# A change to a kernel

A Trainium2 kernel in raw Bass. Each change is traced through the code before it is run; then its result is given, and at the end why.

## The inputs

From the reference program:

~~~python
D_MODEL = 1024
BATCH = 1
SEQ = 256
DEPTH = 1
SSM_WIDTH = D_MODEL
SSM_GROUP = 16
SSM_GROUPS = SSM_WIDTH // SSM_GROUP
SSM_STATE = 64
SSM_CHUNK = 128
DT_MIN = 1e-3
DT_MAX = 1e-1
HEAD_DIM = 64
HEADS_PER_GROUP = D_MODEL // 128
DILATED_GROUPS = ((128, 1), (512, 4), (2048, 16))
N_DIL = len(DILATED_GROUPS)
ATTN_WIDTH = HEADS_PER_GROUP * HEAD_DIM
QKV_WIDTH = N_DIL * ATTN_WIDTH
ROPE_DIM = HEAD_DIM // 4
ROPE_THETA = 500000.0
Q_BLOCK = 128
NEG_INF = -1e30
EPS = 1e-6
SPLITS = (SSM_WIDTH, SSM_WIDTH, QKV_WIDTH, QKV_WIDTH, QKV_WIDTH, ATTN_WIDTH, D_MODEL, D_MODEL)
IN_WIDTH = sum(SPLITS)
HG_HEADS = 4
HG_DK = 128
HG_DV = 128
HG_WIDTH = HG_HEADS * HG_DK
HG_CHUNK = 64
DA_HEADS = 4
DA_HEAD = 64
DA_VDIM = 2 * DA_HEAD
DA_QK_WIDTH = DA_HEADS * 2 * DA_HEAD
DA_WIDTH = DA_HEADS * DA_VDIM
ROPE_THETA_2 = 10000.0
N_GROUPS = 4
EXPERTS_PER_GROUP = 8
N_EXPERTS = N_GROUPS * EXPERTS_PER_GROUP
TOP_K = 2
D_FF_EXPERT = 512
MOE_BLOCK = 128
def setup_inputs(seed=0):
    out = dict(first_inputs(seed))
    for name, value in second_inputs(seed + 1).items():
        if name != "x":
            out[name + "_2"] = value
    return out
def setup_inputs(seed=0):
    import zlib
    import numpy as np
    out = dict(_drawn_inputs(seed))
    spreads = {}
    factors = {'norm_w': 3.113,
     'lam_re': 200.0,
     'lam_im': 2.731,
     'b_re': 2.885,
     'b_im': 4.164,
     'c_im': 2.961,
     'q_norm_w': 3.795,
     'k_norm_w': 4.434,
     'hg_out_norm_2': 28.88,
     'da_k_norm_2': 15.481,
     'da_out_norm_2': 107.351,
     'b_router_group_2': 29.112,
     'b_router_expert_2': 31.856,
     'norm_mix_2': 2.956,
     'da_q_norm_2': 4.734,
     'norm_moe_2': 7.776}
    for name, (base, spread) in spreads.items():
        noise = np.random.default_rng([zlib.crc32(name.encode()), seed]).standard_normal(out[name].shape)
        drawn = base * np.exp(spread * noise) if base else spread * noise
        out[name] = __import__('jax').numpy.asarray(drawn.astype(out[name].dtype))
    for name, factor in factors.items():
        out[name] = (out[name] * factor).astype(out[name].dtype)
    return out
~~~

## The kernel

This version passes the check below. Parts that the changes do not touch are left out, as marked.

~~~python
import math
from contextlib import ExitStack
import numpy as np
import concourse.bass as bass
from concourse import mybir
F32 = mybir.dt.float32
I32 = mybir.dt.int32
ALU = mybir.AluOpType
ACT = mybir.ActivationFunctionType
AX = mybir.AxisListType
P = 128
T = 256
D = 1024
KD = D // P
TT = T // P
# ... lines 16 to 19 left out
HALF_PI = math.pi / 2
# ... lines 21 to 25 left out
ATT_TOKENS = np.arange(T).reshape(P, 2).T
# ... lines 27 to 33 left out
def constants():
# ... lines 35 to 40 left out
    for i in range(2):
        t, s = ATT_TOKENS[i][:, None], ATT_TOKENS.reshape(1, T)
# ... lines 43 to 65 left out
        self.sem, self.made = sem, 0
# ... lines 67 to 70 left out
def link(eng, ins, sig):
    eng.wait_ge(sig.sem, mark(ins, sig))
# ... lines 73 to 86 left out
    def after_read(self, eng, s):
        eng.wait_ge(self.free[s % self.n], s // self.n + 1)
# ... lines 89 to 104 left out
STEPS = 18
# ... lines 106 to 124 left out
def qk_columns(inputs):
    gains = np.concatenate([inputs["q_norm_w"][0], inputs["k_norm_w"][0]])
    gains = np.concatenate([np.ones((6, 16), np.float32), gains[:, 16:]], 1)
    return np.concatenate([gains, gains], 1).T
def column_layout(inputs):
    return np.concatenate([inputs[name][0].reshape(KD, P).T for name in ("norm_w", "d_skip")], 1)
# ... lines 131 to 161 left out
def build(nc, A, out):
    stack = ExitStack()
    with stack:
# ... lines 165 to 173 left out
        hT = sb("hT", [P, KD, T])
        con = sb("con", [P, NCONST])
        small = sb("small", [P, 1024])
        psum = stack.enter_context(nc.psum_tensor("psum", [P, 8, 512], F32))
        banks = [psum[:, i, :] for i in range(8)]
# ... lines 179 to 184 left out
        def carve(start, sizes):
            got, at = [], start
            for n in sizes:
                got.append(area[:, at:at + n])
                at += n
            assert at <= 18944, at
# ... lines 191 to 232 left out
        work = mem[:, 4 * UNIT:6 * UNIT]
        phase = work[:, 0:1024].rearrange("p (b n) -> p b n", b=2)
        sin_t = work[:, 1024:2048].rearrange("p (b n) -> p b n", b=2)
        cos_t = work[:, 2048:3072].rearrange("p (b n) -> p b n", b=2)
        tmp_a, tmp_b = work[:, 3584:4096], work[:, 4096:4608]
        rot_re, rot_im = work[:, 4608:5120], work[:, 5120:5632]
        scan_re = work[:, 5632:6656].rearrange("p (b n) -> p b n", b=2)
        scan_im = work[:, 6656:7680].rearrange("p (b n) -> p b n", b=2)
        pool_tmp = work[:, 7680:8192]
        uT_, BTr_, BTi_, CTr_, CTi_, fa_, fb_, Hr_, Hi_, ptmp2, qT_, kT_, v_ = carve(
            0, [2048, 1024, 1024, 1024, 1024, 512, 512, 1024, 1024, 512, 3072, 3072, 3072])
        uT = uT_.rearrange("p (j t) -> p j t", j=8)
        BTr, BTi = (b.rearrange("p (j s) -> p j s", j=8) for b in (BTr_, BTi_))
        CTr, CTi = (b.rearrange("p (j s) -> p j s", j=8) for b in (CTr_, CTi_))
        fa, fb = (b.rearrange("p (t n) -> p t n", t=32) for b in (fa_, fb_))
        Hr, Hi = (b.rearrange("p (b n) -> p b n", b=2) for b in (Hr_, Hi_))
        qT, kT = (b.rearrange("p (g h t) -> p g h t", g=3, h=4) for b in (qT_, kT_))
        v_tok = v_.rearrange("p (i g n) -> p i g n", i=2, g=3)
        c_raw = [kT_[:, 0:1024], kT_[:, 1024:2048]]
        c_tmp = [qT_[:, 0:1024], qT_[:, 1024:2048]]
        setup_tmp = v_[:, 0:512].rearrange("p (t n) -> p t n", t=32)
        prm = v_[:, 512:512 + 20 * 32].rearrange("p (a t) -> p a t", a=20)
        (LR, LI, DT, LRDT, LIDT, RN, SN, AB, CS, ABR, ABI, DEN, RDEN, NR, T1, T2, T3, T4, FRE, NFIM) = range(20)
        stag = [xres[:, :, :].rearrange("p i n -> p (i n)")[:, 0:1024], xres[:, :, :].rearrange("p i n -> p (i n)")[:, 1024:2048],
                xn[:, :, :].rearrange("p i n -> p (i n)")[:, 0:1024]]
        sq_tmp = xn[:, 1, :]
        normw = small[:, 0:8]
        dskip = small[:, 8:16]
        ss = small[:, 16:18]
        rstd = small[:, 18:20]
        pst = small[:, 20:148].rearrange("p (a t) -> p a t", a=4)
        mag_c, ang_c, frac_c = (pst[:, a, :] for a in range(3))
        qkw = small[:, 148:244].rearrange("p (c n) -> p c n", c=6)
        rope_tmp = [small[:, 244 + 128 * n:372 + 128 * n] for n in range(2)]
        qk_col = small[:, 632:638]
        rope_by_gain = work[:, 3072:3456].rearrange("p (a c i n) -> p a c i n", a=4, c=6, i=2)
        posi = sb("posi", [P, 2], I32)
        posf = small[:, 532:534]
        ropang = small[:, 534:550].rearrange("p (i n) -> p i n", i=2)
        roprn = small[:, 550:566].rearrange("p (i n) -> p i n", i=2)
        ropsin = small[:, 566:582].rearrange("p (i n) -> p i n", i=2)
        ropcos = small[:, 582:598].rearrange("p (i n) -> p i n", i=2)
        hss = [small[:, 972 + 16 * n:988 + 16 * n] for n in range(3)]
        hrs = [small[:, 646 + 16 * n:662 + 16 * n] for n in range(3)]
        small_diag = v_[:, 2048:2304]
        ropt = small[:, 700:956].rearrange("p (n m) -> p n m", n=2)
        mx = small[:, 640:642]
        sm = small[:, 642:644]
        rs = small[:, 644:646]
        pj = Banks([banks[0], banks[1]], [sem("pj0_full"), sem("pj1_full")], [sem("pj0_free"), sem("pj1_free")])
        tp = Banks([banks[2], banks[3]], [sem("tp0_full"), sem("tp1_full")], [sem("tp0_free"), sem("tp1_free")])
        PJ_U, PJ_QKV, PJ_ATT, PJ_GLU, PJ_ZA, PJ_SO, PJ_AO, PJ_WO, PJ_END1 = (
            0, 8, 34, 50, 58, 62, 66, 70, 74)
        TP_X, TP_QK, TP_ATT, TP_M, TP_END1 = 0, 1, 13, 29, 33
        def att_fill(a):
            return PJ_ATT + min(2 * a + 2, 15)
        def zs_fill(m):
            return PJ_ATT + max(2 * m - 1, 0)
        for name, s in ([(f"u{n}", PJ_U + 4 * n + 3) for n in range(2)]
                        + [(name, PJ_QKV + dense_at(name) + 1) for name in DENSE]
                        + [(f"zs{n}", zs_fill(4 * n + 3)) for n in range(2)]
                        + [(f"glu{n}", PJ_GLU + 4 * n + 3) for n in range(2)]
                        + [(f"so{n}", PJ_SO + 2 * n + 1) for n in range(2)]
                        + [("za", PJ_ZA + 3)]
                        + [("ao", PJ_AO + 3)] + [(f"wo{n}", PJ_WO + 2 * n + 1) for n in range(2)]):
            last_fill[name] = s
        con_in, con2_in, x_in, xT_in, par_in, misc_in, bt_in, ct_in, xre_in, cols_in = (sem(s) for s in (
            "con_in", "con2_in", "x_in", "xT_in", "par_in", "misc_in", "bt_in", "ct_in", "xre_in", "cols_in"))
        act1, dve1, pool1 = Signal(sem("act_step1")), Signal(sem("dve_step1")), Signal(sem("pool_step1"))
        sq_done, var_done, diag_ready, hT_ready = sem("sq_done"), sem("var_done"), sem("diag_ready"), sem("hT_ready")
        dt_ready, decay_in, decay_ready = sem("dt_ready"), sem("decay_in"), sem("decay_ready")
        prm_ready, c_step, c_scaled = sem("prm_ready"), Signal(sem("c_step")), sem("c_scaled")
        phase_ready, trig_ready = Signal(sem("phase_ready")), Signal(sem("trig_ready"))
        bu_full, bu_free = sem("bu_full"), Signal(sem("bu_free"))
        scan_done, state_ready, y_part = Signal(sem("scan_done")), Signal(sem("state_ready")), sem("y_part")
        y_free = Signal(sem("y_free"))
        sq_ready = sem("sq_ready")
        rope_in, rope_ready = sem("rope_in"), sem("rope_ready")
        hrs_ready, qk_ready, tables_ready = sem("hrs_ready"), Signal(sem("qk_ready")), sem("tables_ready")
        y_all = sem("y_all")
        lb2 = small[:, 8:16].rearrange("p (r h) -> p r h", r=2)
        hgain = small[:, 28:156]
        dgain = small[:, 156:284].rearrange("p (c n) -> p c n", c=2)
        ogain = small[:, 284:412]
        lamv = small[:, 412:668].rearrange("p (r n) -> p r n", r=4)
        par2_in = sem("par2_in")
        mixw = small[:, 956:964]
        ssq2, ss2, rstd2 = small[:, 964:968].rearrange("p (c i) -> p c i", c=2), small[:, 968:970], small[:, 970:972]
        mixw_in, sq2_done, ss2_ready, root2_ready = (sem(s) for s in ("mixw_in", "sq2_done", "ss2_ready", "root2_ready"))
        xT2_full, diag2_ready, rows2_full, rows2_ready, hT2_ready = (sem(s) for s in (
            "xT2_full", "diag2_ready", "rows2_full", "rows2_ready", "hT2_ready"))
        diag2, rows2, square2 = work[:, 0:256], work[:, 256:512], work[:, 512:2560]
        PAIRS = 16
        p_sb = [work[:, 1024 * n:1024 * n + 1024].rearrange("p (w n) -> p w n", w=2) for n in range(2)]
        pT = [work[:, 2048 + 1024 * n:3072 + 1024 * n].rearrange("p (w n) -> p w n", w=2) for n in range(2)]
        oT = work[:, 4608:5632].rearrange("p (j t) -> p j t", j=4)
        gate_a = work[:, 5632:6656].rearrange("p (j t) -> p j t", j=4)
        gs_, m_, oaT_, mT_ = carve(2048, [2048, 2048, 1024, 2048])
        ths_, tha_ = ring[:, 3, 0:2048], ring[:, 3, 2048:4096]
        zs2_ = mT_
        gs, mT, zs2 = (b.rearrange("p (j t) -> p j t", j=8) for b in (gs_, mT_, zs2_))
# ... lines 334 to 340 stand in the diff
        s_full, s_free, m_ready, p_ready = sem("s_full"), Signal(sem("s_free")), Signal(sem("m_ready")), sem("p_ready")
        pn_ready = sem("pn_ready")
        gel_in, gel_th, g_ready = sem("gel_in"), sem("gel_th"), sem("g_ready")
        zt_ready, glu_used = sem("zt_ready"), sem("glu_used")
        th_za, oa_ready, m_done, x1_done = sem("th_za"), sem("oa_ready"), sem("m_done"), Signal(sem("x1_done"))
        th_s_ready, th_a_ready = sem("th_s_ready"), sem("th_a_ready")
        ATT_STEPS = HEADS
        def heads_and_tile(a):
            return a // 2, a % 2
        def att_fills(a):
            return range(TP_ATT + 2 * a, TP_ATT + 2 * a + 2)
        scope = ExitStack()
        block = scope.enter_context(nc.Block())
        @block.sync
        def _(sp):
            sp.dma_start(con[:, 0:NCONST1], A["constants"][:, 0:NCONST1]).then_inc(con_in, 16)
            sp.dma_start(xres[:, :, :], A["x"][0].rearrange("(i p) n -> p i n", p=P)).then_inc(x_in, 16)
            sp.dma_start(small[:, 0:16], A["columns"]).then_inc(cols_in, 16)
            sp.dma_start(hT[:, :, :], A["xT"]).then_inc(xT_in, 16)
            sp.dma_start(prm[:, 0:3, :].rearrange("p a t -> p (a t)"), A["ssm_par"]).then_inc(par_in, 16)
            load_unit(sp, 0)
            for n, dst in enumerate((BTr_, BTi_)):
                sp.dma_start(dst, A["ssm_b"][n]).then_inc(bt_in, 16)
            load_unit(sp, 1)
            for n in range(2):
                sp.dma_start(c_raw[n], A["ssm_c"][n]).then_inc(ct_in, 16)
            sp.dma_start(con[:, NCONST1:], A["constants"][:, NCONST1:]).then_inc(con2_in, 16)
            for n in range(2, 2 + len(DENSE) + 2):
                load_unit(sp, n)
            sp.wait_ge(qk_ready.sem, 6)
            for s in range(2):
                tp.after_read(sp, TP_QK + 10 + s)
# ... lines 373 to 376 left out
        def _(pool):
            for c, name in enumerate(("q_norm_w", "k_norm_w")):
                pool.dma_start(qkw[:, 3 * c:3 * c + 3, :], A[name][0, :, 0:16].partition_broadcast(P)).then_inc(misc_in, 16)
            pool.dma_start(qk_col, A["qk_columns"]).then_inc(misc_in, 16)
# ... lines 381 to 393 left out
            for pr in range(PAIRS):
# ... lines 395 to 403 left out
                link(pool, pool.tensor_tensor(Hi[:, b], Hi[:, b], ptmp2, ALU.add), state_ready)
            pool.wait_ge(y_free.sem, 8)
# ... lines 406 to 416 left out
        def _(act):
# ... lines 418 to 420 left out
            act.activation(xn[:, 0, :], xres[:, 0, :], ACT.Square, accum_out=ss[:, 0:1])
            act.activation(xn[:, 1, :], xres[:, 1, :], ACT.Square, accum_out=ss[:, 1:2]).then_inc(sq_done, 1)
            act.wait_ge(sq_done, 1)
            act.activation(rstd, ss, ACT.Sqrt, scale=1.0 / D, bias=eps).then_inc(var_done, 1)
            act.wait_ge(par_in, 16)
            act.activation(prm[:, DT, :], prm[:, DT, :], ACT.Exp).then_inc(dt_ready, 1)
            act.wait_ge(decay_in, 1)
            act.activation(mag_c, prm[:, LRDT, :], ACT.Exp)
            act.activation(prm[:, SN, :], frac_c, ACT.Sin, scale=TURN)
            link(act, act.activation(prm[:, AB, :], frac_c, ACT.Abs), act1)
            act.activation(prm[:, CS, :], prm[:, AB, :], ACT.Sin, scale=-TURN, bias=halfpi).then_inc(decay_ready, 1)
            def take_u(j):
                pj.to_read(act, PJ_U + j)
                pj.emptied(act.activation(uT[:, j, :], pj.tile(j)[:, 0:256], ACT.Copy), PJ_U + j)
            def trig(pr):
                b = pr % 2
                act.wait_ge(phase_ready.sem, pr + 1)
                if pr >= 2:
                    act.wait_ge(state_ready.sem, pr - 1)
                mark(act.activation(sin_t[:, b], phase[:, b], ACT.Abs, bias=quarter_off), act1)
                link(act, act.activation(cos_t[:, b], phase[:, b], ACT.Abs), act1)
                mark(act.activation(sin_t[:, b], sin_t[:, b], ACT.Abs, bias=half_off), act1)
                link(act, act.activation(cos_t[:, b], cos_t[:, b], ACT.Abs, bias=half_off), act1)
                act.activation(sin_t[:, b], sin_t[:, b], ACT.Sin, scale=TURN, bias=halfpi_off)
                link(act, act.activation(cos_t[:, b], cos_t[:, b], ACT.Sin, scale=TURN, bias=halfpi_off), trig_ready)
            for j in range(4):
                take_u(j)
            trig(0)
            for j in range(4, 6):
                take_u(j)
            trig(1)
            for j in range(6, 8):
                take_u(j)
            act.wait_ge(rope_in, 1)
            act.activation(ropsin, ropang, ACT.Sin)
            link(act, act.activation(roprn, ropang, ACT.Abs), act1)
# ... lines 457 to 463 stand in the diff
                    name, i = DENSE[d // 2], d % 2
                    s = PJ_QKV + d
                    pj.to_read(act, s)
                    c = int(name[-1])
                    if name[:-1] in "qk":
                        u = 3 * "qk".index(name[:-1]) + c
                        if u >= 3:
                            for q in range(2):
                                tp.to_read(act, TP_QK + 2 * (u - 3) + q)
                        dst = stag[u % 3][:, 512 * i:512 * i + 512]
                    elif name[:-1] == "v":
                        dst = v_tok[:, i, c, :]
                    else:
                        dst = (th_s if name[:-1] == "rs" else th_a)[:, i, 512 * c:512 * c + 512]
                    pj.emptied(act.activation(dst, pj.tile(s)[:, :], ACT.Copy), s)
                    if name[:-1] in "qk":
                        pj.after_read(act, s)
                        for n in range(8 * i, 8 * i + 8):
                            ins = act.activation(sq_tmp[:, 64 * n:64 * n + 64], stag[u % 3][:, 64 * n:64 * n + 64], ACT.Square,
                                                 accum_out=hss[u % 3][:, n:n + 1])
                        if i == 1:
                            ins.then_inc(sq_ready, 1)
                            act.wait_ge(sq_ready, u + 1)
                            act.activation(hrs[u % 3], hss[u % 3], ACT.Sqrt, scale=1.0 / HD, bias=eps).then_inc(hrs_ready, 1)
                if h >= 5 and h % 2 == 1 and (h - 5) // 2 < 6:
                    w = (h - 5) // 2
                    dst = (qT, kT)[w // 3][:, w % 3]
                    for q in range(2):
                        s = TP_QK + 2 * w + q
# ... lines 493 to 507 stand in the diff
                act.activation(zt[a % 2], pj.tile(zs_fill(a))[:, 0:256], ACT.Tanh, scale=0.5).then_inc(zt_ready, 1)
                if a >= 2:
                    pj.to_read(act, att_fill(a - 2))
                for w, s in enumerate(att_fills(a)):
                    tp.to_read(act, s)
                    tp.emptied(act.activation(pT[a % 2][:, w], tp.tile(s)[:, :], ACT.Copy), s)
            for s in range(2):
                pj.after_read(act, PJ_QKV + 24 + s)
            for i in range(2):
                act.activation(th_s[:, i, :], th_s[:, i, :], ACT.Tanh, scale=0.5).then_inc(th_s_ready, 1)
            for m in range(8):
                s = PJ_GLU + m
                pj.to_read(act, s)
                if m >= 2:
                    act.wait_ge(glu_used, m - 1)
                else:
                    pj.after_read(act, zs_fill(6 + m))
                pj.emptied(act.activation(zt[m % 2], pj.tile(s)[:, 0:256], ACT.Tanh, scale=0.25), s)
            for j in range(4):
                s = PJ_ZA + j
                pj.to_read(act, s)
                act.activation(gate_a[:, j, :], pj.tile(s)[:, 0:256], ACT.Tanh, scale=0.5).then_inc(th_za, 1)
            for i in range(2):
                act.activation(th_a[:, i, :], th_a[:, i, :], ACT.Tanh, scale=0.5).then_inc(th_a_ready, 1)
            act.wait_ge(glu_used, 8)
            for s in range(TP_M, TP_M + 4):
                tp.to_read(act, s)
                n = s - TP_M
                tp.emptied(act.activation(mT_[:, 512 * n:512 * n + 512], tp.tile(s)[:, :], ACT.Copy, scale=1.0 / 16), s)
            act.activation(rstd2, eps.to_broadcast([P, 2]), ACT.Sqrt)
            for n in range(4):
                i, c = n % 2, n // 2
                pj.after_read(act, PJ_WO + n)
                ins = act.activation(square2[:, 512 * n:512 * n + 512], xres[:, i, 512 * c:512 * c + 512], ACT.Square, accum_out=ssq2[:, c, i:i + 1])
                ins.then_inc(sq2_done, 1)
            act.wait_ge(ss2_ready, 1)
            act.activation(rstd2, ss2, ACT.Sqrt, scale=1.0 / D, bias=eps).then_inc(root2_ready, 1)
# ... lines 545 to 547 left out
        def _(pe):
            pe.wait_ge(con_in, 16)
            pe.wait_ge(diag_ready, 1)
            pe.matmul(tp.tile(TP_X)[:, 0:256], C("ones"), small_diag, start=True, stop=True).then_inc(tp.full[TP_X % 2], 1)
            def project_u(n, m):
                w = unit_ready(pe, f"u{n}")
                s = PJ_U + 4 * n + m
                pj.to_fill(pe, s)
                for k in range(KD):
                    if s == 0:
                        pe.wait_ge(hT_ready, k + 1)
                    ins = pe.matmul(pj.tile(s)[:, 0:256], w[:, k, P * m:P * m + P], hT[:, k, :], start=(k == 0), stop=(k == KD - 1))
                pj.filled(ins, s)
            def inputs_of_pair(pr):
                if pr >= 1:
                    pe.wait_ge(bu_free.sem, pr)
                j = pr // 2
                for w in range(2):
                    q = 2 * (pr % 2) + w
                    r = slice(32 * q, 32 * q + 32)
                    for n, BT in enumerate((BTr, BTi)):
                        ins = pe.matmul(banks[4 + w][:, 256 * n:256 * n + 256], BT[r, j, :], uT[r, j, :], start=True, stop=True)
                ins.then_inc(bu_full, 1)
            def outputs_of_pair(pr):
                pe.wait_ge(state_ready.sem, pr + 1)
                j = pr // 2
                if pr % 2 == 0 and j >= 2:
                    pe.wait_ge(y_free.sem, j - 1)
                for w in range(2):
                    q = 2 * (pr % 2) + w
                    dst = banks[6 + j % 2][32 * q:32 * q + 32, 0:256]
                    b, c = pr % 2, slice(256 * w, 256 * w + 256)
# ... lines 580 to 585 stand in the diff
            pj.after_read(pe, PJ_U)
            inputs_of_pair(0)
            for m in range(4):
                project_u(1, m)
                if m == 1:
                    inputs_of_pair(1)
            for s in range(2):
                pj.after_read(pe, PJ_U + 6 + s)
            pe.wait_ge(c_scaled, 1)
# ... lines 595 to 607 stand in the diff
                    pe.wait_ge(qk_ready.sem, w + 1)
                    for q in range(2):
                        s = TP_QK + 2 * w + q
                        tp.to_fill(pe, s)
                        for hp in range(2):
                            for i2 in range(2):
# ... lines 614 to 633 stand in the diff
                    tp.to_fill(pe, s)
                    for c in range(4):
                        ins = pe.transpose(tp.tile(s)[:, P * c:P * c + P], p_sb[a % 2][:, w, P * c:P * c + P], ident)
                    tp.filled(ins, s)
            def weigh_values(a):
                for s in att_fills(a):
                    tp.after_read(pe, s)
                j, i = heads_and_tile(a)
                s = att_fill(a)
                pj.to_fill(pe, s)
                for c, (tile, g) in enumerate(((0, 0), (1, 0), (i, 1), (i, 2))):
                    for w in range(2):
                        h = 2 * j + w
                        ins = pe.matmul(pj.tile(s)[64 * w:64 * w + 64, 0:P], v_tok[:, tile, g, 64 * h:64 * h + 64],
                                        pT[a % 2][:, w, P * c:P * c + P], start=(c == 0), stop=(c == 3), tile_position=(0, 64 * w))
# ... lines 649 to 656 stand in the diff
                w = unit_ready(pe, f"zs{a // 4}")
                pj.to_fill(pe, zs_fill(a))
                pj.filled(project_t(pe, w, a % 4, pj.tile(zs_fill(a))[:, 0:256], hT), zs_fill(a))
                if a >= 1:
                    weigh_values(a - 1)
                turn_p(a)
            weigh_values(ATT_STEPS - 1)
            def project_all(names, first, lhs):
                for n, name in enumerate(names):
                    w = unit_ready(pe, name)
                    for i in range(2):
                        s = first + 2 * n + i
                        pj.to_fill(pe, s)
                        pj.filled(project(pe, w, i, pj.tile(s)[:, :], lhs), s)
            pe.wait_ge(g_ready, 2)
            for m in range(8):
                w = unit_ready(pe, f"glu{m // 4}")
                pj.to_fill(pe, PJ_GLU + m)
                pj.filled(project_t(pe, w, m % 4, pj.tile(PJ_GLU + m)[:, 0:256], uT), PJ_GLU + m)
            w = unit_ready(pe, "za")
            for j in range(4):
                pj.to_fill(pe, PJ_ZA + j)
                pj.filled(project_t(pe, w, j, pj.tile(PJ_ZA + j)[:, 0:256], hT), PJ_ZA + j)
            pe.wait_ge(glu_used, 8)
            project_all(["so0", "so1"], PJ_SO, gs)
            pe.wait_ge(oa_ready, 4)
            w = unit_ready(pe, "ao")
            for n in range(4):
                s = PJ_AO + n
                pj.to_fill(pe, s)
# ... lines 687 to 701 left out
            for n in range(4):
# ... lines 703 to 706 left out
                if n == 2:
                    pe.wait_ge(s_free.sem, ATT_STEPS)
# ... lines 709 to 720 left out
        def _(dve):
# ... lines 722 to 736 left out
            link(dve, dve.scalar_tensor_tensor(out=R(LIDT), in0=R(LI), scalar=1.0 / (2 * math.pi), in1=R(DT), op0=ALU.mult, op1=ALU.mult), dve1)
# ... lines 738 to 770 left out
            def rope_angles():
# ... lines 772 to 775 left out
                link(dve, dve.tensor_scalar(roprn, ropang, 1.0 / (2 * math.pi), None, ALU.mult), dve1)
                link(dve, dve.tensor_scalar(roprn, roprn, ROUND, ROUND, ALU.add, ALU.subtract), dve1)
                c1 = 6.28125
                c2 = float(np.float32(np.round((2 * math.pi - c1) * 2 ** 20) / 2 ** 20))
                c3 = 2 * math.pi - c1 - c2
# ... lines 781 to 794 left out
            def rotate_and_scan(pr):
                b = pr % 2
                if pr + 1 < PAIRS:
# ... lines 798 to 808 left out
                link(dve, dve.tensor_tensor(two(tmp_b), two(sin_t[:, b]), bur, ALU.mult), bu_free)
                rotated = mark(dve.tensor_tensor(rot_im, tmp_a, tmp_b, ALU.subtract), dve1)
                if pr >= 2:
                    dve.wait_ge(state_ready.sem, pr - 1)
                for part, (dst, src) in enumerate(((scan_re, rot_re), (scan_im, rot_im))):
                    if part:
                        after(rotated)
                    for w in range(2):
                        c = slice(256 * w, 256 * w + 256)
# ... lines 818 to 820 left out
            def skip(j):
                dve.wait_ge(y_part, 2 * j + 2)
                link(dve, dve.scalar_tensor_tensor(out=uT[:, j, :], in0=uT[:, j, :], scalar=dskip[:, j:j + 1],
                                                   in1=banks[6 + j % 2][:, 0:256], op0=ALU.mult, op1=ALU.add), y_free)
            def norm_rope(w):
                x4 = stag[w % 3].rearrange("p (i h n) -> p i h n", i=2, h=8)
                x3 = stag[w % 3].rearrange("p (h n) -> p h n", h=16)
                dve.wait_ge(hrs_ready, w + 1)
                link(dve, dve.reciprocal(hrs[w % 3], hrs[w % 3]), dve1)
                link(dve, dve.tensor_tensor(x3, x3, bc(hrs[w % 3].unsqueeze(2), [P, 16, 64]), ALU.mult), dve1)
                t0, t1 = (ropt[:, n, :].rearrange("p (i h n) -> p i h n", i=2, h=8) for n in range(2))
                cos1, sin2, cos2, sin1 = (bc(rope_by_gain[:, a, w].unsqueeze(2), [P, 2, 8, 8]) for a in range(4))
                x1, x2 = x4[:, :, :, 0:8], x4[:, :, :, 8:16]
                t2, t3 = (a.rearrange("p (i h n) -> p i h n", i=2, h=8) for a in rope_tmp)
                mark(dve.tensor_tensor(t0, x1, cos1, ALU.mult), dve1)
                mark(dve.tensor_tensor(t1, x2, sin2, ALU.mult), dve1)
                mark(dve.tensor_tensor(t2, x2, cos2, ALU.mult), dve1)
                link(dve, dve.tensor_tensor(t3, x1, sin1, ALU.mult), dve1)
                mark(dve.tensor_tensor(x1, t0, t1, ALU.subtract), dve1)
                link(dve, dve.tensor_tensor(x2, t2, t3, ALU.add), qk_ready)
            angle_sums(0)
            decay_factors()
            rope_angles()
            for pr in range(PAIRS):
                rotate_and_scan(pr)
                if pr == 3:
                    dve.wait_ge(rope_ready, 1)
                    dve.wait_ge(con2_in, 16)
                    for a, (turn, half) in enumerate(((ropcos, 0), (ropsin, 1), (ropcos, 1), (ropsin, 0))):
                        ins = dve.tensor_tensor(rope_by_gain[:, a], bc(turn.unsqueeze(1), [P, 6, 2, 8]),
                                                bc(qkw[:, :, 8 * half:8 * half + 8].unsqueeze(2), [P, 6, 2, 8]), ALU.mult)
                    ins.then_inc(tables_ready, 1)
                    dve.wait_ge(tables_ready, 1)
                    for s in range(2):
                        pj.after_read(dve, PJ_U + 6 + s)
                if pr >= 3 and pr % 2 == 1 and (pr - 3) // 2 < 6:
# ... lines 857 to 863 stand in the diff
                if a >= 2:
                    for s in att_fills(a - 2):
                        tp.to_read(dve, s)
                link(dve, dve.scalar_tensor_tensor(out=p_sb[a % 2], in0=psum[:, 4 + 2 * (a % 2):6 + 2 * (a % 2), :], scalar=ATT_SCALE,
                                                   in1=bc(C(f"mask{i}").unsqueeze(1), [P, 2, 512]), op0=ALU.mult, op1=ALU.add), s_free)
                top = nmax[:, 2 * a:2 * a + 2]
                link(dve, dve.tensor_reduce(top, p_sb[a % 2], AX.X, ALU.max), dve1)
                link(dve, dve.tensor_scalar(top, top, -1.0, None, ALU.mult), m_ready)
            def norm_rows(a):
                dve.wait_ge(p_ready, a + 1)
                link(dve, dve.reciprocal(rrec[:, 2 * a:2 * a + 2], rsum[:, 2 * a:2 * a + 2]), dve1)
                for w in range(2):
                    n = 2 * a + w
                    ins = dve.tensor_scalar(p_sb[a % 2][:, w], p_sb[a % 2][:, w], rrec[:, n:n + 1], None, ALU.mult)
                ins.then_inc(pn_ready, 1)
            def take_output(a):
                j, i = heads_and_tile(a)
# ... lines 881 to 894 stand in the diff
                    mask_and_max(a + 1)
                s = zs_fill(a)
                dve.wait_ge(zt_ready, a + 1)
                pj.emptied(dve.scalar_tensor_tensor(out=zs2[:, a, :], in0=zt[a % 2], scalar=1.0, in1=pj.tile(s)[:, 0:256],
                                                    op0=ALU.add, op1=ALU.mult), s)
                if a >= 1:
                    take_output(a - 1)
            take_output(ATT_STEPS - 1)
            for n in range(2):
                y = uT_[:, 1024 * n:1024 * n + 1024]
                dve.wait_ge(gel_th, n + 1)
                dve.scalar_tensor_tensor(out=y, in0=gel[1 + n], scalar=1.0, in1=y, op0=ALU.add, op1=ALU.mult).then_inc(g_ready, 1)
            dve.wait_ge(g_ready, 2)
            for m in range(8):
                s = PJ_GLU + m
                if m < 2:
                    pj.after_read(dve, zs_fill(6 + m))
                pj.after_read(dve, s)
                link(dve, dve.scalar_tensor_tensor(out=gs[:, m, :], in0=zt[m % 2], scalar=1.0, in1=uT[:, m, :], op0=ALU.add,
                                                   op1=ALU.mult), dve1)
                dve.tensor_tensor(gs[:, m, :], gs[:, m, :], zs2[:, m, :], ALU.mult).then_inc(glu_used, 1)
            for j in range(4):
                s = PJ_ZA + j
                dve.wait_ge(th_za, j + 1)
                pj.emptied(dve.scalar_tensor_tensor(out=gate_a[:, j, :], in0=gate_a[:, j, :], scalar=1.0, in1=pj.tile(s)[:, 0:256],
                                                    op0=ALU.add, op1=ALU.mult), s)
                pj.after_read(dve, s)
                dve.tensor_tensor(oaT[:, j, :], oT[:, j, :], gate_a[:, j, :], ALU.mult).then_inc(oa_ready, 1)
            for n in range(4):
                s = PJ_SO + n
                i, c = n % 2, slice(512 * (n // 2), 512 * (n // 2) + 512)
# ... lines 926 to 929 left out
            for n in range(4):
                s = PJ_AO + n
                i, c = n % 2, slice(512 * (n // 2), 512 * (n // 2) + 512)
# ... lines 933 to 941 left out
            for n in range(4):
                s = PJ_WO + n
                i, c = n % 2, slice(512 * (n // 2), 512 * (n // 2) + 512)
# ... lines 945 to 1060 left out
        def _(act):
            act.wait_ge(lbe_in, 1)
            act.activation(lb2, lb2, ACT.Exp).then_inc(lbe_ready, 1)
            act.wait_ge(lam_in, 1)
            act.activation(lsum, lsum, ACT.Exp).then_inc(lam_ready, 1)
# ... lines 1066 to 1079 left out
            act.activation(e1_, d_, ACT.Exp)
            act.activation(e2_, d_, ACT.Exp, scale=-1.0)
            act.activation(e3_, k_end_diff, ACT.Exp, scale=-1.0)
            act.activation(eend, by_chunk(b_)[:, :, 63], ACT.Exp)
            act.activation(e4_, b_, ACT.Exp).then_inc(exp_ready, 1)
            for i in range(2):
                evacuate(dstag[1][:, 512 * i:512 * i + 512], PJ_DK + i)
            def head_sqrt(n):
                act.wait_ge(dss_ready, n + 1)
                act.activation(drs, dss, ACT.Sqrt, scale=1.0 / 64, bias=eps).then_inc(drs_ready, 1)
            def evacuate_turned(dst, first, n, scale=1.0):
                for s in range(first, first + n):
                    tp.to_read(act, s)
                    at = 512 * (s - first)
                    tp.emptied(act.activation(dst[:, at:at + 512], tp.tile(s)[:, :], ACT.Copy, scale=scale), s)
# ... lines 1095 to 1102 left out
            for i in range(2):
                pj.to_read(act, PJ_HOG + i)
                act.activation(og[:, i, :], pj.tile(PJ_HOG + i)[:, :], ACT.Tanh, scale=0.5).then_inc(th_hog, 1)
            evacuate_turned(ket_, TP_KE, 2)
            act.wait_ge(oss_ready, 1)
            act.activation(ors, oss, ACT.Sqrt, scale=1.0 / P, bias=eps).then_inc(ors_ready, 1)
            for a, h, q, nk in da_pieces():
# ... lines 1110 to 1112 left out
                for w in range(2):
                    n = 2 * a + w
                    ins = act.activation(dp_sb[a % 2][:, w, 0:nk], ds_sb[a % 2][:, w, 0:nk], ACT.Exp, bias=dmax[:, n:n + 1],
                                         accum_out=dsum[:, n:n + 1])
# ... lines 1117 to 1120 left out
                pj.emptied(act.activation(dst, pj.tile(s)[:, :], ACT.Tanh, scale=0.5), s)
                if a >= 2:
                    pj.to_read(act, da_fill(a - 2))
                if a == 0:
                    evacuate_turned(hgT_, TP_HG, 2, scale=0.5)
# ... lines 1126 to 1128 left out
            act.activation(ors, oss, ACT.Sqrt, scale=1.0 / P, bias=eps).then_inc(odr_ready, 1)
            evacuate_turned(daT_, TP_DO, 2)
            evacuate_turned(m2T_, TP_M2, 4, scale=0.5)
            for n in range(4):
                i, c = n % 2, n // 2
                pj.after_read(act, PJ_WOUT + n)
                act.activation(xn[:, i, 512 * c:512 * c + 512], xres[:, i, 512 * c:512 * c + 512], ACT.Square,
                               accum_out=ssq3[:, c, i:i + 1]).then_inc(sq3_done, 1)
# ... lines 1137 to 1142 left out
            act.activation(rstd3, ss3, ACT.Sqrt, scale=1.0 / D, bias=eps).then_inc(var3_done, 1)
        @block.tensor
        def _(pe):
# ... lines 1146 to 1178 left out
            for c in range(4):
                half = slice(64 * (c % 2), 64 * (c % 2) + 64)
                for h in range(4):
                    at = 64 * (2 * h + c // 2)
                    ins = pe.matmul(tp.tile(TP_ST)[half, at:at + 64], krel[:, h, 64 * c:64 * c + 64], qrel[:, h, 64 * c:64 * c + 64],
# ... lines 1184 to 1188 left out
            for c in range(3):
                half, i = slice(64 * (c % 2), 64 * (c % 2) + 64), c // 2
# ... lines 1191 to 1195 left out
            for i in range(2):
                s = PJ_O + i
                pj.to_fill(pe, s)
                for c in (2 * i, 2 * i + 1):
                    half = slice(64 * (c % 2), 64 * (c % 2) + 64)
# ... lines 1201 to 1209 left out
            def da_scores(a, h, q, nk):
                if a == 0:
                    pe.wait_ge(state_done.sem, 3)
                elif a >= 2:
                    pe.wait_ge(ds_free.sem, a - 1)
                for w in range(2):
                    r = slice(64 * w, 64 * w + 64)
# ... lines 1217 to 1299 left out
        def _(dve):
# ... lines 1301 to 1313 left out
            link(dve, dve.tensor_scalar(lam, lam, 0.8 - 0.6 * math.exp(-0.3 * 0), None, ALU.add), dve2)
            link(dve, dve.tensor_scalar(ogain, ogain, 1.0 - (0.8 - 0.6 * math.exp(-0.3 * 0)), None, ALU.mult), dve2)
# ... lines 1316 to 1429 left out
            for n in range(4):
                s = PJ_BHG + n
                i, c = n % 2, slice(512 * (n // 2), 512 * (n // 2) + 512)
# ... lines 1433 to 1436 left out
            for n in range(4):
                s = PJ_BDA + n
                i, c = n % 2, slice(512 * (n // 2), 512 * (n // 2) + 512)
# ... lines 1440 to 1446 left out
            for n in range(4):
                s = PJ_WOUT + n
                i, c = n % 2, slice(512 * (n // 2), 512 * (n // 2) + 512)
# ... lines 1450 to 1465 left out
        def tile3(*shape):
# ... lines 1467 to 1471 left out
            elif len(shape) == 3:
# ... lines 1473 to 1493 left out
        def sweeps_over_groups(eng, group_body, before_sweep=None):
# ... lines 1495 to 1498 left out
            n = eng.value_load(sweeps[0:1, 0:1], min_val=1, max_val=T // SLOTS)
# ... lines 1500 to 1509 left out
        def _(sp):
# ... lines 1511 to 1524 left out
            n = sp.value_load(sweeps[0:1, 0:1], min_val=1, max_val=T // SLOTS)
# ... lines 1526 to 1535 left out
        def _(act):
            act.wait_ge(rstd3_ready, 1)
            for i in range(2):
                act.activation(xn[:, i, :], xres[:, i, :], ACT.Copy, scale=rstd3[:, i:i + 1]).then_inc(xn3_ready, 1)
            act.activation(warm, eps, ACT.Exp)
            act.wait_ge(exp_in3, 2)
            act.activation(gexp, gexp, ACT.Exp)
            act.activation(ediff, ediff, ACT.Exp).then_inc(exp_out3, 1)
            def group(it, g, s, half):
# ... lines 1545 to 1547 left out
                act.activation(th_, banks[0], ACT.Tanh, scale=0.5).then_inc(th_ready, 1)
                act.wait_ge(hidT_full, it + 1)
                act.activation(hidT_, banks[7], ACT.Copy, scale=0.5).then_inc(hidT_ready, 1)
# ... lines 1551 to 1625 left out
        def _(dve):
# ... lines 1627 to 1662 left out
            select(slice(0, GROUP_OF)).then_inc(sel_ready, 1)
# ... lines 1664 to 1679 left out
            def group(it, g, s, half):
# ... lines 1681 to 1685 left out
                for half_of, signal in enumerate((xg_low, xg_high)):
                    ks = slice(4 * half_of, 4 * half_of + 4)
# ... lines 1688 to 1704 left out
            def next_places(s):
                dve.wait_ge(out_done, 64)
                step(dve.tensor_scalar(place[:, :, 0:EXPERTS], place[:, :, 0:EXPERTS], float(SLOTS), None, ALU.subtract))
                select(slice(0, GROUP_OF)).then_inc(shifted, 1)
# ... lines 1709 to 1711 left out
def kernel(**inputs):
# ... lines 1713 to 1718 left out
    laid_out["xT"] = source["x"][0].reshape(T, KD, P).transpose(2, 1, 0)
    laid_out["columns"] = column_layout(source)
    laid_out["qk_columns"] = qk_columns(source)
    laid_out["att_positions"] = source["positions"][0][ATT_TOKENS.T]
# ... lines 1723 to 1730 left out
    out = nc.dram_tensor("out_0", (1, T, D), F32, kind="ExternalOutput").ap()
# ... lines 1732 to 1734 left out
~~~

## The check

Each version is built for the chip and then run in the instruction-level simulator with its race detector on. The run must end, and the outputs must be finite and agree with the reference within bounds. A version can fail by a data race, a semaphore race, a deadlock, NaN or inf, wrong values, a read of memory that it has not written, or a refusal by the build. The simulator fills memory that was never written with NaN and refuses most reads of bytes that still belong to an earlier tile.

## Change 1, to the kernel above

~~~diff
--- before.py
+++ after.py
@@ -334,7 +334,7 @@
         oaT = oaT_.rearrange("p (j t) -> p j t", j=4)
         m_tok, th_s, th_a = (b.rearrange("p (i n) -> p i n", i=2) for b in (m_, ths_, tha_))
         zt = [work[:, 6656 + 256 * n:6912 + 256 * n] for n in range(2)]
-        gel = [gs_[:, 0:1024], m_[:, 0:1024], m_[:, 1024:2048]]
+        gel = [gs_[:, 0:1024], gs_[:, 1024:2048], m_[:, 0:1024]]
         rsum = small[:, 700:716]
         rrec = small[:, 716:732]
         nmax = small[:, 732:748]
@@ -457,7 +457,19 @@
             act.activation(ropcos, roprn, ACT.Sin, scale=-1.0, bias=halfpi).then_inc(rope_ready, 1)
             act.wait_ge(c_scaled, 1)
             act.wait_ge(misc_in, 64)
+            def gelu_tanh(n):
+                act.wait_ge(gel_in, n + 1)
+                act.activation(gel[1 + n], gel[1 + n], ACT.Tanh, scale=math.sqrt(2 / math.pi)).then_inc(gel_th, 1)
+            def exponentials(a):
+                act.wait_ge(m_ready.sem, a + 1)
+                for w in range(2):
+                    n = 2 * a + w
+                    ins = act.activation(p_sb[a % 2][:, w], p_sb[a % 2][:, w], ACT.Exp, bias=nmax[:, n:n + 1], accum_out=rsum[:, n:n + 1])
+                ins.then_inc(p_ready, 1)
             for h in range(STEPS):
+                if h == STEPS - 1:
+                    gelu_tanh(0)
+                    exponentials(0)
                 if 2 <= h + 1 < PAIRS:
                     trig(h + 1)
                 for d in dense_of(h):
@@ -493,15 +505,10 @@
                         tp.to_read(act, s)
                         tp.emptied(act.activation(dst[:, 2 * q:2 * q + 2, :].rearrange("p h t -> p (h t)"), tp.tile(s)[:, :], ACT.Copy,
                                                   scale=qk_col[:, w:w + 1]), s)
-            for n in range(2):
-                act.wait_ge(gel_in, n + 1)
-                act.activation(gel[1 + n], gel[1 + n], ACT.Tanh, scale=math.sqrt(2 / math.pi)).then_inc(gel_th, 1)
+            gelu_tanh(1)
             for a in range(ATT_STEPS):
-                act.wait_ge(m_ready.sem, a + 1)
-                for w in range(2):
-                    n = 2 * a + w
-                    ins = act.activation(p_sb[a % 2][:, w], p_sb[a % 2][:, w], ACT.Exp, bias=nmax[:, n:n + 1], accum_out=rsum[:, n:n + 1])
-                ins.then_inc(p_ready, 1)
+                if a:
+                    exponentials(a)
                 pj.to_read(act, zs_fill(a))
                 if a >= 2:
                     pj.after_read(act, zs_fill(a - 2))
@@ -580,6 +587,20 @@
                     pe.matmul(dst, CTr[:, j, 32 * q:32 * q + 32], Hr[:, b, c], start=True, stop=False, tile_position=(0, 32 * q))
                     ins = pe.matmul(dst, CTi[:, j, 32 * q:32 * q + 32], Hi[:, b, c], start=False, stop=True, tile_position=(0, 32 * q))
                 ins.then_inc(y_part, 1)
+            def scores(a):
+                if a == 0:
+                    pe.wait_ge(bu_free.sem, PAIRS)
+                elif a == 1:
+                    pe.wait_ge(y_free.sem, 8)
+                else:
+                    pe.wait_ge(s_free.sem, a - 1)
+                j, i = heads_and_tile(a)
+                for g, at, keys in ((0, 0, slice(0, T)), (1, T, slice(P * i, P * i + P)), (2, T + P, slice(P * i, P * i + P))):
+                    for w in range(2):
+                        r = slice(64 * w, 64 * w + 64)
+                        ins = pe.matmul(banks[4 + 2 * (a % 2) + w][:, at:at + keys.stop - keys.start],
+                                        qT[r, g, j, P * i:P * i + P], kT[r, g, j, keys], start=True, stop=True)
+                ins.then_inc(s_full, 1)
             for m in range(4):
                 project_u(0, m)
             pe.wait_ge(bt_in, 32)
@@ -595,13 +616,19 @@
             for h in range(STEPS):
                 if 2 <= h < PAIRS:
                     inputs_of_pair(h)
+                if h >= PAIRS:
+                    outputs_of_pair(h - 2)
+                if h == STEPS - 1:
+                    for s in range(2):
+                        tp.after_read(pe, TP_QK + 10 + s)
+                    scores(0)
                 for d in dense_of(h):
                     w = unit_ready(pe, DENSE[d // 2])
                     s = PJ_QKV + d
                     pj.to_fill(pe, s)
                     of_tokens = project_att if DENSE[d // 2][0] in "qkv" else lambda *of: project(*of, hT)
                     pj.filled(of_tokens(pe, w, d % 2, pj.tile(s)[:, :]), s)
-                if h >= 2:
+                if 2 <= h < PAIRS:
                     outputs_of_pair(h - 2)
                 if h >= 5 and h % 2 == 1 and (h - 5) // 2 < 6:
                     w = (h - 5) // 2
@@ -614,20 +641,6 @@
                                 ins = pe.transpose(tp.tile(s)[:, 256 * hp + P * i2:256 * hp + P * i2 + P],
                                                    stag[w % 3][:, 512 * i2 + P * (2 * q + hp):512 * i2 + P * (2 * q + hp) + P], ident)
                         tp.filled(ins, s)
-            def scores(a):
-                if a == 0:
-                    pe.wait_ge(bu_free.sem, PAIRS)
-                elif a == 1:
-                    pe.wait_ge(y_free.sem, 8)
-                else:
-                    pe.wait_ge(s_free.sem, a - 1)
-                j, i = heads_and_tile(a)
-                for g, at, keys in ((0, 0, slice(0, T)), (1, T, slice(P * i, P * i + P)), (2, T + P, slice(P * i, P * i + P))):
-                    for w in range(2):
-                        r = slice(64 * w, 64 * w + 64)
-                        ins = pe.matmul(banks[4 + 2 * (a % 2) + w][:, at:at + keys.stop - keys.start],
-                                        qT[r, g, j, P * i:P * i + P], kT[r, g, j, keys], start=True, stop=True)
-                ins.then_inc(s_full, 1)
             def turn_p(a):
                 pe.wait_ge(pn_ready, a + 1)
                 for w, s in enumerate(att_fills(a)):
@@ -649,8 +662,6 @@
                 pj.filled(ins, s)
             for s in range(2):
                 pj.after_read(pe, PJ_QKV + 24 + s)
-                tp.after_read(pe, TP_QK + 10 + s)
-            scores(0)
             for a in range(ATT_STEPS):
                 if a + 1 < ATT_STEPS:
                     scores(a + 1)
@@ -857,7 +868,12 @@
                     norm_rope((pr - 3) // 2)
                 if pr >= 3 and pr % 2 == 1:
                     skip((pr - 3) // 2)
-            skip(7)
+            def gelu_inside(n):
+                y = uT_[:, 1024 * n:1024 * n + 1024]
+                link(dve, dve.tensor_tensor(gel[0], y, y, ALU.mult), dve1)
+                link(dve, dve.tensor_scalar(gel[0], gel[0], 0.044715, 1.0, ALU.mult, ALU.add), dve1)
+                dve.tensor_tensor(gel[1 + n], gel[0], y, ALU.mult).then_inc(gel_in, 1)
+                dve.wait_ge(gel_in, n + 1)
             def mask_and_max(a):
                 j, i = heads_and_tile(a)
                 dve.wait_ge(s_full, a + 1)
@@ -881,14 +897,10 @@
                 s = att_fill(a)
                 pj.to_read(dve, s)
                 pj.emptied(dve.tensor_copy(oT[:, j, :].rearrange("p (n r) -> p r n", r=2)[:, i, :], pj.tile(s)[:, 0:P]), s)
-            dve.wait_ge(state_ready.sem, PAIRS)
-            for n in range(2):
-                y = uT_[:, 1024 * n:1024 * n + 1024]
-                link(dve, dve.tensor_tensor(gel[0], y, y, ALU.mult), dve1)
-                link(dve, dve.tensor_scalar(gel[0], gel[0], 0.044715, 1.0, ALU.mult, ALU.add), dve1)
-                dve.tensor_tensor(gel[1 + n], gel[0], y, ALU.mult).then_inc(gel_in, 1)
-                dve.wait_ge(gel_in, n + 1)
+            gelu_inside(0)
+            skip(7)
             mask_and_max(0)
+            gelu_inside(1)
             for a in range(ATT_STEPS):
                 norm_rows(a)
                 if a + 1 < ATT_STEPS:
~~~

### Trace

1. Hunks in order.
- `gel`: `gel[1]` moves to `gs_[:, 1024:2048]`, `gel[2]` to `m_[:, 0:1024]`.
- ACT: `gelu_tanh` and `exponentials` become functions. `gelu_tanh(0)` and `exponentials(0)` run at h = 17, before `dense_of(17)`. `gelu_tanh(1)` follows the loop, which then skips the exponentials for a = 0.
- PE: `scores` is defined earlier. At h = 16 and 17 `outputs_of_pair` precedes the dense work. At h = 17 the waits on tp slots 11 and 12 and `scores(0)` (banks 4, 5) follow it. The old call and its tp waits go.
- DVE: `gelu_inside(0)`, `skip(7)`, `mask_and_max(0)`, `gelu_inside(1)`. The wait `state_ready.sem, PAIRS` goes.

2. Byte homes, in fp32 columns of the area. First carve: uT 0-2048, BTr 2048-3072, BTi 3072-4096, CTr 4096-5120, CTi 5120-6144, fa/fb 6144-7168, Hr 7168-8192, Hi 8192-9216. Second carve from 2048: gs 2048-4096, m 4096-6144, oaT 6144-7168, mT 7168-9216. So `gel[0]` is BTr, `gel[1]` is now BTi (it was CTr), and `gel[2]` is now CTr (it was CTi).

3. Does `gelu_inside(0)` overwrite BTr or BTi while PE still reads them? Their last printed reader is `inputs_of_pair(15)` at h = 15, whose last matmul increments `bu_full` to 16. DVE reads that pair's PSUM in `rotate_and_scan(15)`; the wait itself is in left-out lines, but the product with `bur` uses that result and precedes `gelu_inside(0)`. Matmuls complete in program order according to the Trainium skill's TensorE page, so all BT reads are over. CTr and CTi, which `outputs_of_pair(15)` still reads then, are not touched by call 0. The old `gel[1]` would have hit CTr, so the remapping is what permits the early call.

4. Is uT 0:1024 final at that point? It holds j = 0 to 3, written by `skip(0..3)` at pr = 3, 5, 7, 9. Each is linked, so DVE waits for its completion. PE's reads of these columns ended with pair 7. The operands are fp32 in SBUF on full partitions, and the three operations are the old ones.

5. `gelu_inside(1)` reads uT j = 4 to 7. `skip(7)` precedes it and is linked on `y_free`. It writes CTr, last read by `outputs_of_pair(15)`. `skip(7)` waits `y_part >= 16`, which is that call's increment. `gel[0]` is reused after `dve.wait_ge(gel_in, 1)` covered the earlier product. ACT may be running tanh in BTi meanwhile; call 1 writes only BTr and CTr.

6. What did the removed `state_ready` wait guard? Pool's reads of the work area and writes of Hr/Hi. `outputs_of_pair(15)` waits `state_ready.sem >= 16`, then raises `y_part` to 16, which `skip(7)` needs. Thus `mask_and_max(0)` (work 0-1024, formerly phase), p_sb[1] (1024-2048, sin_t) and zs2 (Hr/Hi) all come after it through PE. On DVE only `gelu_inside(0)` lacks this order, and it touches none of these regions. ACT's zt writes (work 6656-7168, inside scan_im) follow `m_ready >= 1`, hence the same chain.

7. `scores(0)` operands. qT and kT last change in ACT at h = 15, w = 5, slots TP_QK + 10 and 11, that is 11 and 12. PE waits free[1] >= 6 and free[0] >= 7 before `scores(0)`. ACT reaches h = 15 without needing anything from PE's h = 17. Banks 4 and 5 were last read by DVE in pair 15; `bu_free.sem >= 16` covers that. The two row halves go to different banks, so row tiles do not share one.

8. PE order by hand. h = 15: inputs 15, dense, outputs 13, transposes w = 5. h = 16: outputs 14, dense_of(16). h = 17: outputs 15, tp waits, scores 0, dense_of(17). Outputs 14 is j = 7 in bank 7 and waits `y_free >= 6`, met by `skip(5)` at pr = 13. No pair is repeated or missed: h = 2..15 give 0..13.

9. Can the new ACT block starve PE? ACT at h = 17 waits `gel_in >= 1`. DVE gets there after pair 15 and `skip(6)`, which need trig(15) (ACT h = 14) and y_part 14 (PE h = 15). Then `m_ready >= 1` needs `skip(7)`, y_part 16 and s_full 1. All three PE pieces stand before PE's `dense_of(17)`. PE's dense_of(16) is emptied by ACT in h = 16, already past. Afterwards both enter dense_of(17), and no cycle appears. `gelu_tanh(1)` waits gel_in 2; DVE reaches `gelu_inside(1)` without p_ready. `norm_rows(0)` then waits p_ready 1, already given.

10. Counts. p_ready is raised once per a: 0 in the step loop, 1 to 7 and on by `if a:`. s_full has one increment per a; `scores(1)` waits y_free 8 and is met by `skip(7)`, before DVE's `mask_and_max(1)`. gel_in and gel_th each reach 2. Each has one incrementing engine.

11. Small columns. rsum 700-716 and nmax 732-748 lie inside ropt 700-956. ropt's last use is norm_rope(5) at pr = 13 on DVE, linked, before nmax is written; ACT writes rsum after m_ready. hss begins at 972 and hrs ends at 694, so neither meets them. The masks come with con2_in, awaited at pr = 3.

12. Later readers of gel. DVE multiplies `gel[1 + n]` by y after `gel_th >= n + 1`, then waits `g_ready >= 2` before writing gs (m = 4 to 7 overlie `gel[1]`). m_tok is written after that. The final multiply uses the same list, so producer and consumer agree.

13. Does an earlier y_free 8 expose anything? Pool waits `y_free.sem, 8` and continues in left-out lines. dskip (small 8-16) is then dead. lamv 412-668 covers qk_col 632-638, read by ACT at h = 15. Previously dense_of(17)'s `to_fill` stood before y_part 16 and tended to order that read first; now the tp waits come after outputs 15. Whether Pool writes lamv there, and with which extra wait, is not printed. SP does print waits on the last two QK tp slots before its own later loads. The point stays open.

14. Removed tp waits before turn_p(0) are replaced by the earlier ones plus `tp.to_fill`. The pj waits for slots 24 and 25 of PJ_QKV remain, so v_tok is covered before `weigh_values`.

15. Weighing: no printed line shows a fault. The riskiest new access is `gelu_inside(0)` writing BTi before `skip(7)`, closed by the matmul completion behind `bu_full` 16. The one residue is a possible race in unseen Pool loads over qk_col. The forecast is a pass.

Verdict before the run: it passes the check (chance of passing: 77 in 100).

### Result

The version failed with a data race.

~~~text
RaceCondition: Single-core race (core 0)
WRITE(small) without proper synchronization with prior op READ(small) which is Activation instruction #253, but this WRITE is only synchronized with Activation instructions through #250. The current op is SDMA packets on SWDGE queue 0 (qPoolDynamic) engines 0,1,2,3,4,5,6,7,8,9,10,11,12,13,14,15 (#11 on engine 0).
Prior Instruction I-785 : ACT Activation wait:S[tp0_full]>=7 out=[dt.float32@mem_set+39936:[[43520, 128], [1, 512]]] in=[dt.float32@psum_set+1024:[[4096, 128], [1, 512]], 0, dt.float32@small_set+637:[[1024, 128], [1, 1]], 0] func=ActivationFunctionType.Copy  update:S[tp0_free]++1
Current Instruction I-369 :  PL DMACopy out=[dt.float32@small_set+412:[[1024, 128], [1, 256]]] in=[dt.float32@in_da_lambda_2_set:[[0, 128], [1, 256]]] queue=qPoolDynamic mode=Copy oob_is_err=True cce_op=AluOpType.bypass single_packet=False ant_dge_precooked=False  update:S[par2_in]+=16
~~~

## Trying a fix

Step 13 found it: #253 is the slot-12 evacuation (`tp0_full` >= 7) reading `qk_col` column 637, and I-369 overwrites 412-668. PE must take its slot 11 and 12 waits before `outputs_of_pair(15)`, so that `y_part` 16 and `y_free` 8 carry that read to Pool.

~~~diff
--- before.py
+++ after.py
@@ -617,9 +617,10 @@
                 if 2 <= h < PAIRS:
                     inputs_of_pair(h)
+                if h == STEPS - 1:
+                    for s in range(2):
+                        tp.after_read(pe, TP_QK + 10 + s)
                 if h >= PAIRS:
                     outputs_of_pair(h - 2)
                 if h == STEPS - 1:
-                    for s in range(2):
-                        tp.after_read(pe, TP_QK + 10 + s)
                     scores(0)
                 for d in dense_of(h):
~~~

`skip(7)` needs `y_part` 16, now raised after PE has seen both evacuations, so `y_free` 8 orders every `qk_col` read before the Pool load. ACT empties slots 11 and 12 at h = 15 and needs only PE work from h = 15 or earlier, so the moved waits close no cycle. No count or address changes. The remaining risk is another access that the old place of `dense_of(17)` ordered and that lies in left-out lines. Chance of passing: 86 in 100.

The patched version passed the check.

The run confirms that `y_free` 8 now orders the `qk_col` reads before Pool's load, whose line is left out; the patched version was not run on a chip. The patch cures the fault and keeps the early tanh and scores. It gives up letting `outputs_of_pair(15)` overlap ACT's last two q/k evacuations. Taking both slot waits on Pool after its `y_free` wait would be another place to mend.

## Why change 1 failed

Bytes that ACT reads may be overwritten by Pool's DMA only behind a wait or an explicit drain that covers the last reader's completion; the code and the message show the case. Before the change, `outputs_of_pair(15)` stood after `dense_of(17)`, whose `to_fill` waits likely rested on ACT's h = 16 evacuations, issued after the h = 15 reads; the lines of `dense_of` and `to_fill` are left out. After it, no wait of PE before `y_part` 16 covered those reads.

On a chip no printed line else holds the DMA back; landing early, it would scale the last k columns by lambda data. That damage was not run.

The trace in hindsight. Step 13 reached the place and did not follow it through: it ended with "The point stays open". Step 15 kept it only as "a possible race in unseen Pool loads over qk_col", ranked the BTi write as the riskiest new access, and forecast a pass, which held only if Pool had some extra wait.

The printed code already carried the suspicion. `par2_in` is declared right under `lamv`, Pool prints `pool.wait_ge(y_free.sem, 8)`, and the waits on `TP_QK + 10 + s` stood one statement too late to enter the chain behind that count. SP's own waits on those slots, cited in step 13, order SP's loads and not Pool's. The slot numbers and counts in steps 7 and 8 recount correctly.

To carry over. When a block that raises a semaphore is moved ahead of other waits on its engine, list every engine waiting on that semaphore's descendants, and check for each buffer they overwrite that the shortened chain still covers its last reader, small per-column operands included.
